# A change to a kernel

A Trainium2 kernel in Tile. Each change is traced through the code before it is run; then its result is given, and at the end why.

## The inputs

From the reference program:

~~~python
D_MODEL = 1024
BATCH = 1
SEQ = 512
DEPTH = 2
GRID_W = 64
CTX_LEN = 256
EPS = 1e-6
FOURIER_HEADS = 4
FOURIER_HEAD_DIM = D_MODEL // 8
FOURIER_WIDTH = FOURIER_HEADS * FOURIER_HEAD_DIM
HEAD_DIM = 64
N_Q_HEADS = (D_MODEL // 2) // HEAD_DIM
N_KV_HEADS = 2
GQA_GROUP = N_Q_HEADS // N_KV_HEADS
ATTN_WIDTH = N_Q_HEADS * HEAD_DIM
KV_WIDTH = N_KV_HEADS * HEAD_DIM
Q_END = FOURIER_WIDTH + ATTN_WIDTH
IN_WIDTH = Q_END + 2 * KV_WIDTH
MIX_WIDTH = FOURIER_WIDTH + ATTN_WIDTH
WINDOW = 128
BLOCK = 128
ROPE_THETA = 10000.0
POOL_WINDOWS = (2, 4, 8, 16)
POOL_GROUP = D_MODEL // len(POOL_WINDOWS)
FFN_HIDDEN = ((-(-8 * D_MODEL // 3)) + 255) // 256 * 256
N_EVEN = (DEPTH + 1) // 2
N_ODD = DEPTH // 2
kernel_name = "hybrid_fourier_window_pool_dit"
_drawn_inputs = setup_inputs
def setup_inputs(seed: int = 0) -> dict:
    key = jax.random.key(seed)
    ks = jax.random.split(key, 18)
    f32 = jnp.float32
    def nrm(k, shape, s=1.0):
        return s * jax.random.normal(k, shape, f32)
    return {
        'x': nrm(ks[0], (BATCH, SEQ, D_MODEL)),
        'c': nrm(ks[1], (BATCH, D_MODEL)),
        'ctx': nrm(ks[2], (BATCH, CTX_LEN, D_MODEL)),
        'c_ctx': nrm(ks[3], (D_MODEL,)),
        'ada_w': nrm(ks[4], (DEPTH, D_MODEL, 6 * D_MODEL), 0.5 * D_MODEL ** -0.5),
        'ada_b': nrm(ks[5], (DEPTH, 6 * D_MODEL), 0.02),
        'norm_mix_g': 1.0 + nrm(ks[6], (DEPTH, D_MODEL), 0.05),
        'norm_ffn_g': 1.0 + nrm(ks[7], (DEPTH, D_MODEL), 0.05),
        'mix_in_w': nrm(ks[8], (N_EVEN, D_MODEL, IN_WIDTH), D_MODEL ** -0.5),
        'mix_out_w': nrm(ks[9], (N_EVEN, MIX_WIDTH, D_MODEL), MIX_WIDTH ** -0.5),
        'attn_sink': nrm(ks[10], (N_EVEN, N_Q_HEADS), 0.5),
        'pool_w': nrm(ks[11], (N_ODD, len(POOL_WINDOWS), POOL_GROUP, POOL_GROUP), POOL_GROUP ** -0.5),
        'pool_scale': 1.0 + nrm(ks[12], (N_ODD, D_MODEL), 0.1),
        'ffn_w1': nrm(ks[13], (DEPTH, D_MODEL, FFN_HIDDEN), D_MODEL ** -0.5),
        'ffn_w3': nrm(ks[14], (DEPTH, D_MODEL, FFN_HIDDEN), D_MODEL ** -0.5),
        'ffn_w2': nrm(ks[15], (DEPTH, FFN_HIDDEN, D_MODEL), FFN_HIDDEN ** -0.5),
        'final_g': 1.0 + nrm(ks[16], (D_MODEL,), 0.05),
    }
def setup_inputs(seed=0):
    import zlib
    import numpy as np
    out = dict(_drawn_inputs(seed))
    spreads = {}
    factors = {'ctx': 3.798, 'norm_mix_g': 3.625, 'norm_ffn_g': 2.669, 'attn_sink': 8.0}
    for name, (base, spread) in spreads.items():
        noise = np.random.default_rng([zlib.crc32(name.encode()), seed]).standard_normal(out[name].shape)
        drawn = base * np.exp(spread * noise) if base else spread * noise
        out[name] = __import__('jax').numpy.asarray(drawn.astype(out[name].dtype))
    for name, factor in factors.items():
        out[name] = (out[name] * factor).astype(out[name].dtype)
    return out
~~~

## The kernel

This version passes the check below.

~~~python
from contextlib import ExitStack
import concourse.bass as bass
import concourse.tile as tile
from concourse import mybir
from concourse.masks import make_identity
from concourse._compat import with_exitstack
F32 = mybir.dt.float32
F32R = mybir.dt.float32r
BF16 = mybir.dt.bfloat16
AF = mybir.ActivationFunctionType
ALU = mybir.AluOpType
AX = mybir.AxisListType
PSUM = bass.MemoryType.PSUM
P = 128
T = 512
L = 256
KT = 8
D = 1024
NHID = 22
GROUPS = [(0, 8), (8, 8), (16, 6)]
EPS = 1e-6
WINS = (2, 4, 8, 16)
NEG = -1e38
TC_ARGS = {}
@with_exitstack
def kernel_body(
    ctx: ExitStack,
    tc: tile.TileContext,
    xT: bass.AP,
    cond: bass.AP,
    condR: bass.AP,
    ctxT: bass.AP,
    adaP: bass.AP,
    adaR: bass.AP,
    adaB: bass.AP,
    gains: bass.AP,
    sink: bass.AP,
    wa: bass.AP,
    wf: bass.AP,
    wo: bass.AP,
    wp: bass.AP,
    w1: bass.AP,
    w3: bass.AP,
    w2a: bass.AP,
    w2b: bass.AP,
    rope: bass.AP,
    dft: bass.AP,
    band: bass.AP,
    outT: bass.AP,
):
    nc = tc.nc
    cp = ctx.enter_context(tc.tile_pool(name="cp", bufs=1))
    wp_ = ctx.enter_context(tc.tile_pool(name="wp", bufs=3))
    pb = ctx.enter_context(tc.tile_pool(name="pb", bufs=2))
    mm = ctx.enter_context(tc.tile_pool(name="mm", bufs=3, space=PSUM))
    fl = ctx.enter_context(tc.tile_pool(name="fl", bufs=1, space=PSUM))
    ss = ctx.enter_context(tc.tile_pool(name="ss", bufs=2, space=PSUM))
    def act(out, in_, func=AF.Copy, **kw):
        return nc.scalar.activation(out=out, in_=in_, func=func, **kw)
    def f32(ap):
        return ap.bitcast(F32)
    def big(name):
        return pb.tile([P, 4, T], F32R, tag="b8", bufs=4, name=name)
    def pick(pool, tag):
        return pb if tag == "tmp" else pool
    cond_sb = cp.tile([P, KT, 2], F32, name="cond_sb")
    nc.sync.dma_start(out=cond_sb, in_=cond)
    h = cp.tile([P, KT, T], F32, name="h")
    for i in range(4):
        nc.sync.dma_start(out=h[:, 2 * i:2 * i + 2, :], in_=xT[:, 2 * i:2 * i + 2, :])
    adaB_sb = cp.tile([P, 2, 48], F32, name="adaB_sb")
    nc.sync.dma_start(out=adaB_sb, in_=adaB)
    g_sb = cp.tile([P, 6, KT], F32, name="g_sb")
    nc.sync.dma_start(out=g_sb, in_=gains)
    sink_sb = cp.tile([P, 8], F32, name="sink_sb")
    nc.sync.dma_start(out=sink_sb, in_=sink)
    ones = cp.tile([P, P], F32, name="ones")
    nc.vector.memset(ones, 1.0)
    eps = cp.tile([P, 1], F32, name="eps")
    nc.vector.memset(eps, EPS)
    ident = cp.tile([P, P], F32, name="ident")
    make_identity(nc, ident)
    identb = cp.tile([P, P], BF16, name="identb")
    nc.vector.tensor_copy(identb, ident)
    mask_f = wp_.tile([P, 2, P], F32, tag="whi", bufs=3, name="mask_f")
    nc.vector.memset(mask_f, 0.0)
    nc.gpsimd.affine_select(out=mask_f[:, 0, :], in_=mask_f[:, 0, :], pattern=[[1, P]],
                            compare_op=ALU.is_ge, fill=NEG, base=0, channel_multiplier=-1)
    nc.gpsimd.affine_select(out=mask_f[:, 1, :], in_=mask_f[:, 1, :], pattern=[[-1, P]],
                            compare_op=ALU.is_ge, fill=NEG, base=0, channel_multiplier=1)
    mask = cp.tile([P, 2, P], BF16, name="mask")
    nc.vector.tensor_copy(mask, mask_f)
    nsink = cp.tile([P, 8], F32, name="nsink")
    nc.vector.tensor_scalar_mul(nsink, sink_sb, -1.0)
    condB = cp.tile([P, D], F32, name="condB")
    def raw_tile(n, name):
        return wp_.tile([P, n], F32, tag="raw", bufs=4, name=name)
    alt = {"pool": None}
    class Stream:
        def __init__(self, units, LD=4, LS=2):
            self.units, self.LD, self.LS, self.raw, self.ready, self.used = units, LD, LS, [], [], 0
        def load(self, n):
            while len(self.raw) < min(n, len(self.units)):
                src, m = self.units[len(self.raw)]
                self.raw.append(raw_tile(m, "w_r"))
                nc.sync.dma_start(out=self.raw[-1], in_=src)
        def fill(self, used):
            while len(self.ready) < min(used + self.LS, len(self.units)):
                k = len(self.ready)
                self.load(k + 1)
                n = self.units[k][1]
                pool, t = (wp_, "") if alt["pool"] is None or k % 2 == 0 else (alt["pool"], "2")
                hi = pool.tile([P, n], F32R, tag="whi" + t, bufs=3, name="w_h")
                act(hi, self.raw[k])
                lo = pool.tile([P, n], F32R, tag="wlo" + t, bufs=3, name="w_l")
                nc.vector.tensor_tensor(lo, self.raw[k], f32(hi), op=ALU.subtract)
                self.ready.append((hi, lo))
            self.load(used + self.LD)
        def get(self):
            self.used += 1
            self.fill(self.used)
            return self.ready[self.used - 1]
        def peek(self, n):
            self.load(self.used + n + 1)
            return self.raw[self.used + n]
    def passes(acc, w, m, start, stop):
        (wh, wl), (mh, ml) = w, m
        nc.tensor.matmul(acc, wh, mh, start=start, stop=False)
        nc.tensor.matmul(acc, wl, mh, start=False, stop=False)
        nc.tensor.matmul(acc, wh, ml, start=False, stop=stop)
    def ada_load(src, alloc):
        units = []
        for u in range(4):
            units.append(alloc())
            nc.sync.dma_start(out=units[-1], in_=src[:, 2 * u:2 * u + 2, :].rearrange("p k c -> p (k c)"))
        return units
    def ada_cols(rows, ps2, nt, ncond):
        for t in range(nt):
            nc.tensor.transpose(ps2[:, t * P:(t + 1) * P], rows[:, t * P:(t + 1) * P], ident)
        red = cp.tile([P, nt, ncond], F32, tag=f"adared{nt}", bufs=2, name="red")
        v = ps2.rearrange("p (t g c) -> p t c g", t=nt, g=4, c=32)[:, :, 0:ncond, :]
        nc.vector.tensor_reduce(out=red, in_=v, op=ALU.add, axis=AX.X)
        return red
    ada = [cp.tile([P, 48], F32, name=f"ada{l}") for l in range(2)]
    class AdaCols:
        def __init__(self, blocks):
            self.tasks = [(l, t) for l, t0 in blocks for t in range(t0, t0 + 8)]
            self.raw, self.done = [], 0
        def load(self, n):
            while len(self.raw) < min(n, len(self.tasks)):
                l, t = self.tasks[len(self.raw)]
                self.raw.append(raw_tile(1024, "ada_r"))
                nc.sync.dma_start(out=self.raw[-1], in_=adaR[48 * l + t])
        def step(self, ahead=1):
            if self.done == len(self.tasks):
                return
            self.load(self.done + 1)
            (l, t), r = self.tasks[self.done], self.raw[self.done]
            nc.vector.scalar_tensor_tensor(out=r, in0=r, scalar=1.0, in1=condB, op0=ALU.mult, op1=ALU.mult,
                                           accum_out=ada[l][:, t:t + 1])
            self.done += 1
            if t % 8 == 7:
                c = slice(t - 7, t + 1)
                nc.vector.tensor_tensor(ada[l][:, c], ada[l][:, c], adaB_sb[:, l, c], op=ALU.add)
            self.load(self.done + ahead)
    class Norm:
        def __init__(self, pool, n, warm_at=1, sq=("tmp", 8, "tmp", 8), eng=None, direct=1, pool_at=()):
            self.pool_at = pool_at
            self.pool, self.n, self.warm_at, self.sq, self.eng = pool, n, warm_at, sq, eng
            self.nacc, self.parts = KT - direct, []
        def add(self, kt, src):
            sq, n = self.sq, self.n
            s = pick(self.pool, sq[0] if kt else sq[2]).tile([P, n], F32, tag=sq[0] if kt else sq[2], bufs=sq[1] if kt else sq[3], name="sq")
            if kt in self.pool_at:
                nc.gpsimd.tensor_tensor(s, src, src, op=ALU.mult)
            else:
                act(s, src, AF.Square)
            if kt == self.warm_at:
                warm = cp.tile([P, 1], F32, tag="warm", bufs=2, name="warm")
                act(warm, s[:, 0:1], AF.Sqrt)
            if kt == 0 or kt >= self.nacc:
                self.parts.append(s)
            else:
                (self.eng or nc.vector).tensor_tensor(self.parts[0], self.parts[0], s, op=ALU.add)
        def rstd_cols(self, ps=None):
            if ps is None:
                ps = mm.tile([P, 512], F32, tag="mm", name="nrm_ps")
            nb = self.n // P
            for m, src_ in enumerate(self.parts):
                for b in range(nb):
                    nc.tensor.matmul(ps[:, b:b + 1], src_[:, b * P:(b + 1) * P], ones[:, 0:1],
                                     start=(m == 0 and b == 0), stop=(m == len(self.parts) - 1 and b == nb - 1))
            std = cp.tile([P, nb], F32, tag="stdc", bufs=2, name="std")
            act(std, ps[:, 0:nb], AF.Sqrt, scale=1.0 / D, bias=eps)
            rs = cp.tile([P, nb], F32, tag="stdc", bufs=2, name="rs")
            nc.vector.reciprocal(out=rs, in_=std)
            return rs
        def rstd(self, evac=False, banks=None):
            n, nb = self.n, self.n // P
            R = 32 * nb
            ps = banks[0] if banks else mm.tile([P, 512], F32, tag="mm", name="nrm_ps")
            for m, src_ in enumerate(self.parts):
                for b in range(nb):
                    nc.tensor.matmul(ps[32 * b:32 * b + 32, 0:P], ones[:, 0:32], src_[:, b * P:(b + 1) * P],
                                     start=(m == 0), stop=(m == len(self.parts) - 1), tile_position=(0, 32 * b))
            std = cp.tile([P, P], F32, tag="std", bufs=2, name="std")
            act(std[:R], ps[:R, 0:P], AF.Sqrt, scale=1.0 / D, bias=eps[:R])
            rs = cp.tile([P, P], F32, tag="std", bufs=2, name="rs")
            nc.vector.reciprocal(out=rs[:R], in_=std[:R])
            bc = banks[1] if banks else mm.tile([P, 512], F32, tag="mm", name="bc_ps")
            for b in range(nb):
                nc.tensor.matmul(bc[:, b * P:(b + 1) * P], ident[:R, 32 * b:32 * b + 1].broadcast_to([R, P]),
                                 rs[:R], start=True, stop=True)
            if not evac:
                return bc[:, :n]
            rstd = self.pool.tile([P, n], F32, tag="Uh" if n == T else "gr", bufs=1, name="rstd")
            act(rstd, bc[:, :n])
            return rstd
    class Lead:
        def __init__(self, l, A, alloc, wb):
            self.l, self.A, self.alloc, self.hs = l, A, alloc, []
            self.wb = [wb[:, 0:P], wb[:, P:2 * P]]
        def shift(self, m, raw):
            for k in range(KT):
                b, r = ada[self.l][:, 24 + k:25 + k], raw[:, k * P:(k + 1) * P]
                if k == 0:
                    nc.vector.tensor_scalar_mul(self.wb[m], r, b)
                else:
                    nc.vector.scalar_tensor_tensor(out=self.wb[m], in0=r, scalar=b, in1=self.wb[m], op0=ALU.mult,
                                                   op1=ALU.add)
        def add(self, kt):
            hi, lo = self.alloc(kt, 0), self.alloc(kt, 1)
            scaled(h[:, kt, :], self.A[:, kt:kt + 1], hi, lo)
            self.hs.append((hi, lo))
        def product(self):
            for m in range(2):
                self.shift(m, ws.peek(m))
            ws_ = [ws.get() for _ in range(2)]
            self.hp = ss.tile([P, 1024], F32, tag="s", name="h_ps")
            for kt in range(KT):
                s_ = slice(kt * P, (kt + 1) * P)
                for m, w in enumerate(ws_):
                    passes(self.hp[:, m * 512:(m + 1) * 512], (w[0][:, s_], w[1][:, s_]), self.hs[kt], kt == 0,
                           kt == KT - 1)
            ps = mm.tile([P, 512], F32, tag="mm", name="sh_ps")
            for m in range(2):
                nc.tensor.matmul(ps[:, m:m + 1], self.wb[m], ones[:, 0:1], start=True, stop=True)
            b = cp.tile([P, 2], F32, tag="lb", bufs=1, name="lb")
            act(b, ps[:, 0:2])
            self.b = b
        def result(self, rstd, sf):
            rb = sf("rb")
            act(rb, rstd)
            rstd = rb
            z1 = sf("z1")
            nc.vector.tensor_tensor(z1, self.hp[:, 0:512], rstd, op=ALU.mult)
            si = sf("si")
            act(si, z1, AF.Silu, bias=self.b[:, 0:1])
            z3 = sf("z3")
            nc.vector.tensor_tensor(z3, self.hp[:, 512:1024], rstd, op=ALU.mult)
            av = sf("av")
            nc.vector.scalar_tensor_tensor(out=av, in0=z3, scalar=self.b[:, 1:2], in1=si, op0=ALU.add, op1=ALU.mult)
            return av
    def scaled(h_, a, hi, lo):
        act(hi, h_, scale=a)
        nc.vector.scalar_tensor_tensor(out=lo, in0=h_, scalar=a, in1=f32(hi), op0=ALU.mult, op1=ALU.subtract)
    def norm_apply(pool, src, n, rstd, A, B, hi, lo, late=None):
        u = pb.tile([P, n], F32, tag="tmp", bufs=8, name="nrm_u")
        nc.vector.scalar_tensor_tensor(out=u, in0=src, scalar=A, in1=rstd, op0=ALU.mult, op1=ALU.mult)
        act(hi, u, AF.Identity, bias=B)
        if late:
            late()
        def low():
            nc.vector.scalar_tensor_tensor(out=lo, in0=u, scalar=B, in1=f32(hi), op0=ALU.add, op1=ALU.subtract)
        if late is None:
            low()
        return low
    def scale_cols(l, t0, gi, name):
        a = cp.tile([P, KT], F32, name=name)
        nc.vector.scalar_tensor_tensor(out=a, in0=ada[l][:, t0:t0 + KT], scalar=1.0, in1=g_sb[:, gi, :],
                                       op0=ALU.add, op1=ALU.mult)
        return a
    def ffn_units(l):
        u = []
        for gi, (j0, nj) in enumerate(GROUPS):
            for j in range(j0, j0 + nj):
                u += [(w1[l, j], 1024), (w3[l, j], 1024)]
            u += [(w2a[l, gi, dt] if gi < 2 else w2b[l, dt], nj * P) for dt in range(KT)]
        return u
    def wo_unit(dt, half):
        return wo[dt][:, half * 512:half * 512 + 512], 512
    ws = Stream([(wf[i], 1024) for i in range(4)] + [wo_unit(dt, half) for half in range(2) for dt in range(KT)]
                + ffn_units(0) + [(wp[0], 1024), (wp[1], 1024)] + ffn_units(1))
    with ExitStack() as es:
        pa = es.enter_context(tc.tile_pool(name="pa", bufs=1))
        pt = es.enter_context(tc.tile_pool(name="pt", bufs=2))
        def sl(name, n=512, dt=F32, tag="tmp", bufs=8):
            return pick(pt, tag).tile([P, n], dt, tag=tag, bufs=bufs, name=name)
        condS = sl("condS", n=256, tag="gr", bufs=1).rearrange("p (k c) -> p k c", k=KT)
        nc.vector.memset(condS, 0.0)
        act(condS[:, :, 0:2], cond_sb, AF.Silu)
        warm = cp.tile([P, 1], F32, tag="warm", bufs=2, name="warm")
        act(warm, ones[:, 0:1], AF.Sqrt)
        nx = Norm(pt, T, warm_at=None, direct=KT, pool_at=(1, 4))
        for k in range(KT):
            nx.add(k, h[:, k, :])
        xn = []
        s1 = ss.tile([P, 1024], F32, tag="s", name="s_kv")
        s2 = ss.tile([P, 1024], F32, tag="s", name="s_cx")
        rstd_x = nx.rstd(banks=(s1[:, 0:512], s2[:, 0:512]))
        ctx_sb = [sl("ctx_sb", tag="ft", bufs=4) for _ in range(4)]
        ctx_v = [ctx_sb[k // 2][:, (k % 2) * L:(k % 2 + 1) * L] for k in range(KT)]
        XH, XL = [[big(n) for _ in range(2)] for n in ("XH", "XL")]
        perm_sb = pa.tile([P, P], F32, name="perm_sb")
        St = sl("St", tag="Ul", bufs=1)
        misc = s2[:, 512:1024]
        mcols, nu = [], [0]
        def unit():
            nu[0] += 1
            return raw_tile(512, "ada_q") if nu[0] % 3 == 0 else sl("ada_q", tag="q", bufs=8)
        adau = []
        def ada_rows(units, ps, n):
            for u, r in enumerate(units):
                for k in range(2):
                    kt = 2 * u + k
                    g = kt % 4
                    nc.tensor.matmul(ps[32 * g:32 * g + 32, :], condS[:, kt, :], r[:, k * n:(k + 1) * n],
                                     start=(kt < 4), stop=(kt >= 4), tile_position=(0, 32 * g))
        def mod_rows(kt):
            ada_rows(adau[kt], misc[:, 0:256], 256)
            rows = sl("rows", n=256)
            act(rows, misc[:, 0:256])
            return rows
        def mod_cols(kt, rows):
            red = ada_cols(rows, misc[:, 256:512], 2, 2)
            m = cp.tile([P, 2, 2], F32, name=f"mcol{kt}")
            b = adaB_sb[:, 0, kt:kt + 9:8]
            nc.vector.tensor_tensor(m, red, b.unsqueeze(2).broadcast_to([P, 2, 2]), op=ALU.add)
            a = cp.tile([P, 2], F32, name=f"acol{kt}")
            nc.vector.tensor_scalar(a, m[:, 1, :], 1.0, g_sb[:, 0, kt:kt + 1], op0=ALU.add, op1=ALU.mult)
            mcols.append((a, m))
        wkv = []
        war = []
        def load_kt(kt):
            raw = sl("wa_r", n=774, tag="d3", bufs=8)[:, 0:768]
            adau.append(ada_load(adaP[kt], unit))
            nc.sync.dma_start(out=raw, in_=wa[kt])
            war.append(raw)
        wsp = []
        def split_w(kt):
            raw = war[kt]
            wh = wp_.tile([P, 512], F32R, tag="whi", bufs=3, name="wa_h")
            act(wh, raw[:, 0:512])
            wl = wp_.tile([P, 512], F32R, tag="wlo", bufs=3, name="wa_l")
            nc.vector.tensor_tensor(wl, raw[:, 0:512], f32(wh), op=ALU.subtract)
            if kt % 2 == 0:
                wkv.append([sl("wkv", n=640, dt=F32R, tag="p", bufs=10) for _ in range(2)])
            kh, kl = [t[:, (kt % 2) * 256:(kt % 2) * 256 + 256] for t in wkv[-1]]
            act(kh, raw[:, 512:768])
            nc.vector.tensor_tensor(kl, raw[:, 512:768], f32(kh), op=ALU.subtract)
            wsp.append((wh, wl, kh, kl))
        def prep_x(kt):
            a, m = mcols[kt]
            xh, xl = XH[kt // 4][:, kt % 4, :], XL[kt // 4][:, kt % 4, :]
            norm_apply(pt, h[:, kt, :], T, rstd_x, a[:, 0:1], m[:, 0, 0:1], xh, xl)
            xn.append((xh, xl))
        def project_x(kt, tiles):
            wh, wl, kh, kl = wsp[kt]
            for j in tiles:
                if j < 2:
                    w = (kh[:, j * P:(j + 1) * P], kl[:, j * P:(j + 1) * P])
                else:
                    w = (wh[:, (j - 2) * P:(j - 1) * P], wl[:, (j - 2) * P:(j - 1) * P])
                passes(accs[j], w, xn[kt], kt == 0, kt == KT - 1)
        cn = []
        def prep_ctx(kt):
            a, m = mcols[kt]
            c = sl("cn", dt=F32R, tag="gf"[kt % 2], bufs=(2, 4)[kt % 2])
            ch, cl = c[:, 0:L], c[:, L:2 * L]
            norm_apply(pt, ctx_v[kt], L, rstd_c, a[:, 1:2], m[:, 0, 1:2], ch, cl)
            cn.append((ch, cl))
        def project_ctx(kt):
            for j in range(2):
                c0 = (kt % 2) * 256 + j * P
                w = [t[:, c0:c0 + P] for t in wkv[kt // 2]]
                passes(s2[:, j * L:(j + 1) * L], w, cn[kt], kt == 0 and j == 0, kt == KT - 1 and j == 1)
        dh, dl = [], []
        def dft_constants():
            for c0, n in ((0, 772), (772, 774)):
                dr = raw_tile(n, "dft_r")
                nc.sync.dma_start(out=dr, in_=dft[:, c0:c0 + n])
                a = sl("dh", n=774, dt=F32R, tag="d3", bufs=8)
                act(a[:, :n], dr)
                b = sl("dl", n=774, dt=F32R, tag="d3", bufs=8)
                nc.vector.tensor_tensor(b[:, :n], dr, f32(a[:, :n]), op=ALU.subtract)
                dh.append(a)
                dl.append(b)
        acol = AdaCols([(0, 16), (0, 24), (0, 32)])
        for kt in range(3):
            load_kt(kt)
        split_w(0)
        mod_cols(0, mod_rows(0))
        prep_x(0)
        split_w(1)
        accs = [s1[:, 0:512], s1[:, 512:1024]]
        accs += [mm.tile([P, 512], F32, tag="mm", name=f"q_ps{j}") for j in range(3)]
        accs.append(fl.tile([P, 512], F32, tag="fl", name="q_ps3"))
        rows = mod_rows(1)
        for kt in range(KT):
            if kt + 3 < KT:
                load_kt(kt + 3)
            project_x(kt, (0,))
            if kt + 1 < KT:
                mod_cols(kt + 1, rows)
                prep_x(kt + 1)
            project_x(kt, (1, 2, 3))
            if kt + 2 < KT:
                rows = mod_rows(kt + 2)
                split_w(kt + 2)
            if kt == 3:
                for i in range(4):
                    nc.sync.dma_start(out=ctx_sb[i], in_=ctxT[:, 2 * i:2 * i + 2, :].rearrange("p k t -> p (k t)"))
                nc.sync.dma_start(out=perm_sb, in_=rope[:, 0:P])
                nc.sync.dma_start(out=St, in_=rope[:, P + 512:P + 1024])
                nc.sync.dma_start(out=condB, in_=condR)
                act(condB, condB, AF.Silu)
            if kt == 5:
                ncx = Norm(pt, L, sq=("g", 2, "f", 4))
                for k in range(KT):
                    ncx.add(k, ctx_v[k])
            project_x(kt, (4, 5))
            if kt == 6:
                Ct = sl("Ct", tag="Uh", bufs=1)
                nc.sync.dma_start(out=Ct, in_=rope[:, P:P + 512])
                rstd_c = ncx.rstd(evac=True, banks=(misc[:, 0:128], misc[:, 256:512]))
                for k in range(3):
                    prep_ctx(k)
                dft_constants()
                ws.fill(0)
        KH = [sl(f"KH{i}", n=774, dt=F32R, tag="d3", bufs=8) for i in range(2)]
        KL = [sl(f"KL{i}", n=774, dt=F32R, tag="d3", bufs=8) for i in range(2)]
        QS = [sl(f"QS{i}", dt=F32R, tag="q", bufs=8) for i in range(8)]
        VS = pa.tile([P, 6, 2, 64], F32, name="VS")
        def take(src, sw):
            r0 = sl("r_0", n=640, tag="p", bufs=10)[:, 0:512]
            act(r0, src)
            return r0, sw
        def swap(r0, sw):
            nc.tensor.matmul(sw, perm_sb, r0, start=True, stop=True)
            t1 = sl("r_t1")
            nc.gpsimd.tensor_tensor(t1, r0, Ct, op=ALU.mult)
            return t1, sw
        def rot(t1, sw):
            t2 = sl("r_t2")
            nc.vector.tensor_tensor(t2, sw, St, op=ALU.mult)
            r = sl("r_r")
            nc.vector.tensor_tensor(r, t1, t2, op=ALU.add)
            return r
        def split_k(src, c0, n):
            for kv in range(2):
                a, b = slice(64 * kv, 64 * kv + 64), slice(64 - 64 * kv, 128 - 64 * kv)
                act(KH[kv][a, c0:c0 + n], src[a, :])
                nc.vector.tensor_tensor(KL[kv][a, c0:c0 + n], src[a, :], f32(KH[kv][a, c0:c0 + n]), op=ALU.subtract)
                act(KH[kv][b, c0:c0 + n], src[a, :])
                act(KL[kv][b, c0:c0 + n], f32(KL[kv][a, c0:c0 + n]))
        def split_q(j, r):
            for kv in range(2):
                a, b = slice(64 * kv, 64 * kv + 64), slice(64 - 64 * kv, 128 - 64 * kv)
                q = QS[4 * kv + j]
                act(q[a, :], r[a, :])
                nc.vector.tensor_tensor(q[b, :], r[a, :], f32(q[a, :]), op=ALU.subtract)
        def values(c, v, vp):
            n = v.shape[-1] // P
            for b in range(n):
                nc.tensor.transpose(vp[:, b * P:(b + 1) * P], v[:, b * P:(b + 1) * P], ident)
            act(VS[:, c:c + n, :, :].rearrange("p b k d -> p (b k d)"), vp)
        qps = accs[2:]
        k0 = take(s1[:, 0:512], s1[:, 0:512])
        q3 = take(qps[3], None)
        vt = [sl("vt"), sl("vt", n=L)]
        for k in range(2):
            prep_ctx(k + 3)
            project_ctx(k)
        k0 = swap(*k0)
        q0 = take(qps[0], qps[0])
        act(vt[0], s1[:, 512:1024])
        for k in range(2, KT):
            if k + 3 < KT:
                prep_ctx(k + 3)
            project_ctx(k)
            if k == 4:
                kr = rot(*k0)
                split_k(kr, 0, 512)
        q0 = swap(*q0)
        q1 = take(qps[1], qps[1])
        q2 = take(qps[2], qps[2])
        def dcon(t, c0, n, rows=P):
            return (dh[t][:rows, c0:c0 + n], dl[t][:rows, c0:c0 + n])
        CD, SD = dcon(0, 0, P), dcon(0, P, P)
        CE = [dcon(0, 256 + 258 * i, 258) for i in range(2)]
        SO = [dcon(1, 258 * i, 258) for i in range(2)]
        RW = dcon(1, 516, 258, rows=2)
        us = []
        def fourier_in(i):
            w = ws.get()
            fp = fl.tile([P, 512], F32, tag="fl", name="f_ps")
            for kt in range(KT):
                s_ = slice(kt * P, (kt + 1) * P)
                passes(fp, (w[0][:, s_], w[1][:, s_]), xn[kt], kt == 0, kt == KT - 1)
                if kt == KT - 1:
                    us.append(sl("f_sb", tag="f", bufs=4))
                    act(us[-1], fp)
                yield
        def fourier_dft(i):
            f = us[i]
            U = sl("U", n=514, tag="ft", bufs=4)
            nc.vector.memset(U[:, 257:259], 0.0)
            nc.vector.tensor_copy(U[:, 0:257:256], f[:, 0:257:256])
            nc.vector.tensor_tensor(U[:, 1:256], f[:, 1:256], f[:, 511:256:-1], op=ALU.add)
            nc.vector.tensor_tensor(U[:, 259:514], f[:, 1:256], f[:, 511:256:-1], op=ALU.subtract)
            uh = sl("Uh", n=514, dt=F32R, tag="Uh", bufs=1)
            act(uh, U)
            ul = sl("Ul", n=514, dt=F32R, tag="Ul", bufs=1)
            nc.vector.tensor_tensor(ul, U, f32(uh), op=ALU.subtract)
            yield
            gp = fl.tile([P, 512], F32, tag="fl", name="g_ps")
            for b in range(4):
                c0 = (0, 128, 258, 386)[b]
                passes(gp[:, b * P:(b + 1) * P], (uh[:, c0:c0 + P], ul[:, c0:c0 + P]), CD if b < 2 else SD, True, True)
            gh = sl("gh", dt=F32R, tag="g", bufs=2)
            gl = sl("gl", dt=F32R, tag="g", bufs=2)
            act(gh, gp)
            nc.vector.tensor_tensor(gl, gp, f32(gh), op=ALU.subtract)
            yield
            ep = fl.tile([P, 512], F32, tag="fl", name="e_ps")
            passes(ep[0:2, 384:512], (uh[:, 256:258], ul[:, 256:258]), CD, True, True)
            rr = sl("rr", n=256, dt=F32R, tag="gr", bufs=1)
            rh, rl = rr[:, 0:P], rr[:, P:256]
            act(rh[0:2], ep[0:2, 384:512])
            nc.vector.tensor_tensor(rl[0:2], ep[0:2, 384:512], f32(rh[0:2]), op=ALU.subtract)
            for b in range(2):
                c = slice(b * P, (b + 1) * P)
                passes(ep[:, 0:258], (gh[:, c], gl[:, c]), CE[b], b == 0, False)
            passes(ep[:, 0:258], (rh[0:2], rl[0:2]), RW, False, True)
            e = sl("e_sb", n=258, tag="ft", bufs=4)
            act(e, ep[:, 0:258])
            yield
            op = fl.tile([P, 512], F32, tag="fl", name="o_ps")
            for b in range(2):
                c = slice((2 + b) * P, (3 + b) * P)
                passes(op[:, 0:258], (gh[:, c], gl[:, c]), SO[b], b == 0, b == 1)
            y = sl("y_sb", tag="ft", bufs=4)
            nc.vector.tensor_tensor(y[:, 0:256], e[:, 0:256], op[:, 0:256], op=ALU.subtract)
            nc.vector.tensor_tensor(y[:, 511:255:-1], e[:, 1:257], op[:, 1:257], op=ALU.add)
            act(YH[:, i, :], y)
            nc.gpsimd.tensor_tensor(YL[:, i, :], y, f32(YH[:, i, :]), op=ALU.subtract)
            yield
        mixed = []
        def blocks(i):
            return [b for b in (i - 1, i, i + 1) if 0 <= b < 4]
        def scores(i, jp, s_, st):
            kv, j = s_ % 2, 2 * jp + s_ // 2
            nb, b0 = len(blocks(i)), blocks(i)[0]
            lo_, hi_ = 512 - nb * P, 768
            nm, sm, Ps = st
            c1 = 2 * kv + s_ // 2
            q = QS[4 * kv + j][:, i * P:(i + 1) * P]
            sp = ss.tile([P, 1024], F32, tag="s", name="s_ps")
            for c, (k0, n) in ((lo_, (b0 * P, nb * P)), (512, (512, 256))):
                nc.tensor.matmul(sp[:, c:c + n], q, KH[kv][:, k0:k0 + n], start=True, stop=False)
                nc.tensor.matmul(sp[:, c:c + n], q, KL[kv][:, k0:k0 + n], start=False, stop=(c == 512))
            masks = [(b, 0 if b < i else 1) for b in blocks(i) if b != i]
            for mi, (b, which) in enumerate(masks):
                c = lo_ + (b - b0) * P
                nc.tensor.matmul(sp[:, c:c + P], identb, mask[:, which, :], start=False,
                                 stop=(mi == len(masks) - 1))
            mx = sl("mx", n=1, tag="mx", bufs=4)
            nc.vector.tensor_reduce(out=mx, in_=sp[:, lo_:hi_], op=ALU.max, axis=AX.X)
            nc.vector.tensor_scalar(nm[:, c1:c1 + 1], mx, -0.125, nsink[:, 4 * kv + j:4 * kv + j + 1],
                                    op0=ALU.mult, op1=ALU.min)
            p = sl("p", n=640, tag="p", bufs=10)
            act(p[:, :hi_ - lo_], sp[:, lo_:hi_], AF.Exp, scale=0.125, bias=nm[:, c1:c1 + 1],
                accum_out=sm[:, c1:c1 + 1])
            Ps[c1] = p
        def recip(jp, nm, sm):
            d4 = sl("d4", n=4, tag="d4", bufs=2)
            nc.vector.tensor_tensor(d4.rearrange("p (k j) -> p k j", k=2), nm.rearrange("p (k j) -> p k j", k=2),
                                    sink_sb.rearrange("p (k j) -> p k j", k=2)[:, :, 2 * jp:2 * jp + 2], op=ALU.add)
            e4 = sl("e4", n=4, tag="e4", bufs=2)
            act(e4, d4, AF.Exp)
            s4 = sl("s4", n=4, tag="s4", bufs=2)
            nc.vector.tensor_tensor(s4, sm, e4, op=ALU.add)
            r4 = sl("r4", n=4, tag="r4", bufs=4)
            nc.vector.reciprocal(out=r4, in_=s4)
            return r4
        def attn_out(i, jp, st):
            kbs = blocks(i) + [4, 5]
            N = len(kbs)
            nm, sm, Ps = st
            def turn(n):
                tp = mm.tile([P, 512], F32, tag="mm", name="t_ps")
                for c in range(4):
                    nc.tensor.transpose(tp[:, c * P:(c + 1) * P], Ps[c][:, n * P:(n + 1) * P], ident)
                th = sl("th")
                act(th, tp)
                return th
            ops = mm.tile([P, 512], F32, tag="mm", name="pv_ps")
            th = turn(0)
            r4 = recip(jp, nm, sm)
            for n in range(N):
                nxt = turn(n + 1) if n + 1 < N else None
                for kv in range(2):
                    nc.tensor.matmul(ops[64 * kv:64 * kv + 64, 0:256], VS[:, kbs[n], kv, :],
                                     th[:, 256 * kv:256 * kv + 256], start=(n == 0), stop=(n == N - 1),
                                     tile_position=(0, 64 * kv))
                th = nxt
                yield
            rp = mm.tile([P, 512], F32, tag="mm", name="rb_ps")
            for j in range(2):
                for kv in range(2):
                    c = 2 * kv + j
                    nc.tensor.matmul(rp[64 * kv:64 * kv + 64, j * P:(j + 1) * P],
                                     r4[:, c:c + 1].broadcast_to([P, 64]), ident, start=True, stop=True,
                                     tile_position=(0, 64 * kv))
            rb = sl("rb")[:, 0:256]
            act(rb, rp[:, 0:256])
            o = sl("o")[:, 0:256]
            nc.vector.tensor_tensor(o, ops[:, 0:256], rb, op=ALU.mult)
            ov = o.rearrange("p (j t) -> p j t", j=2)
            oh = OH[:, 2 * jp:2 * jp + 2, i * P:(i + 1) * P]
            act(oh, ov)
            nc.vector.tensor_tensor(OL[:, 2 * jp:2 * jp + 2, i * P:(i + 1) * P], ov, f32(oh), op=ALU.subtract)
            yield
        def mix_part(dt, half, mh, ml):
            w = ws.get()
            acc = (fl if half == 0 else mm).tile([P, 512], F32, tag="fl" if half == 0 else "mm", name="mo_ps")
            for k in range(4):
                s_ = slice(k * P, (k + 1) * P)
                passes(acc, (w[0][:, s_], w[1][:, s_]), (mh[:, k, :], ml[:, k, :]), k == 0, k == 3)
                if k == 3:
                    nc.vector.scalar_tensor_tensor(out=h[:, dt, :], in0=acc, scalar=ada[0][:, 16 + dt:17 + dt],
                                                   in1=h[:, dt, :], op0=ALU.mult, op1=ALU.add)
                yield
        def inputs():
            for n in range(4):
                yield from fourier_in(n)
        def dfts():
            for n in range(4):
                yield from fourier_dft(n)
        def mixes():
            for dt in range(KT):
                yield from mix_part(dt, 0, YH, YL)
        f_in, f_dft, f_mix = inputs(), dfts(), mixes()
        def run(gen, n):
            for _ in range(n):
                next(gen, None)
        def pinned(engine, f, *a):
            last = next(q for q in reversed(nc.cur_bb.bb.instructions) if q.engine == engine)
            with tc.issue_after(last):
                f(*a)
        def stats():
            return sl("nm", n=4, tag="nm", bufs=4), sl("sm", n=4, tag="sm", bufs=4), [None] * 4
        run(f_in, 4)
        kc = s2[:, 0:256]
        act(vt[1], s2[:, 256:512])
        split_k(kc, 512, 256)
        r = rot(*q0)
        split_q(0, r)
        q1 = swap(*q1)
        run(f_in, 4)
        vp = ss.tile([P, 1024], F32, tag="s", name="v_ps")
        values(0, vt[0], vp[:, 0:512])
        values(4, vt[1], vp[:, 512:768])
        run(f_in, 4)
        units = [(i, jp) for i in range(4) for jp in range(2)]
        st = stats()
        for s_ in range(4):
            scores(0, 0, s_, st)
            if s_ == 0:
                q2 = swap(*q2)
                split_q(1, rot(*q1))
            if s_ == 1:
                q3 = swap(q3[0], mm.tile([P, 512], F32, tag="mm", name="sw_ps"))
            if s_ > 1:
                split_q(s_, rot(*(q2, q3)[s_ - 2]))
            run(f_in, 3)
        ADA, DFT, MIX = (2, 2, 2, 2, 4, 4, 4, 4), (0, 5, 5, 6, 0, 0, 0, 0), (0, 0, 0, 0, 9, 9, 8, 6)
        def fill(u, n, N):
            def due(c):
                return c[u] * (n + 1) // N - c[u] * n // N
            if u == 0:
                run(f_in, 2)
            run(f_dft, due(DFT))
            run(f_mix, due(MIX))
            for _ in range(due(ADA)):
                pinned(mybir.EngineType.DVE, acol.step)
        for u, (i, jp) in enumerate(units):
            out = attn_out(i, jp, st)
            if u < 7:
                st = stats()
            for n in range(len(blocks(i)) + 2):
                if u < 7 and n < 4:
                    scores(*units[u + 1], n, st)
                next(out)
                fill(u, n, len(blocks(i)) + 2)
            if u == 0:
                run(f_in, 32)
                YH, YL, OH, OL = [big(n) for n in ("YH", "YL", "OH", "OL")]
            for _ in out:
                pass
        run(f_mix, 32)
        while acol.done < len(acol.tasks):
            acol.step()
        nrm = Norm(pt, T)
        Af = scale_cols(0, 32, 2, "Af0")
        lead = Lead(0, Af, lambda kt, m: sl("hA", n=(512, 640)[m], dt=F32R, tag="qp"[m], bufs=(8, 10)[m])[:, 0:512],
                    sl("wb", tag="g", bufs=2))
        for dt in range(KT):
            for _ in mix_part(dt, 1, OH, OL):
                pass
            nrm.add(dt, h[:, dt, :])
            lead.add(dt)
        rstd = nrm.rstd()
        lead.product()
    pf = ctx.enter_context(tc.tile_pool(name="pf", bufs=2))
    alt["pool"] = pf
    def sf(name, n=512, dt=F32, tag="tmp", bufs=8):
        return pick(pf, tag).tile([P, n], dt, tag=tag, bufs=bufs, name=name)
    acol1 = AdaCols([(0, 40)] + [(1, 8 * k) for k in range(6)])
    def ffn(l, rstd, A, lead, each=None):
        nrm = Norm(pf, T)
        hn, late = [], []
        for kt in range(KT):
            if kt % 4 == 0:
                HH, HL = big("hnh"), big("hnl")
            hh, hl = HH[:, kt % 4, :], HL[:, kt % 4, :]
            late.append(norm_apply(pf, h[:, kt, :], T, rstd, A[:, kt:kt + 1], ada[l][:, 24 + kt:25 + kt], hh, hl,
                                   late[-1] if late else (lambda: None)))
            hn.append((hh, hl))
        late[-1]()
        for gi, (j0, nj) in enumerate(GROUPS):
            a = []
            for j in range(j0, j0 + nj):
                if j == 0:
                    av = lead.result(rstd, sf)
                else:
                    wA, wB = ws.get(), ws.get()
                    hp = ss.tile([P, 1024], F32, tag="s", name="h_ps")
                    for kt in range(KT):
                        s_ = slice(kt * P, (kt + 1) * P)
                        for m, w in enumerate((wA, wB)):
                            passes(hp[:, m * 512:(m + 1) * 512], (w[0][:, s_], w[1][:, s_]), hn[kt], kt == 0,
                                   kt == KT - 1)
                    si = sf("si")
                    act(si, hp[:, 0:512], AF.Silu)
                    av = sf("av")
                    nc.vector.tensor_tensor(av, si, hp[:, 512:1024], op=ALU.mult)
                ah, al = sf("ah", dt=F32R, tag="a", bufs=24), sf("al", dt=F32R, tag="a", bufs=24)
                act(ah, av)
                nc.vector.tensor_tensor(al, av, f32(ah), op=ALU.subtract)
                a.append((ah, al))
                if l == 0 and j > 1:
                    for _ in range(3):
                        acol1.step()
            for dt in range(KT):
                wh, wl = ws.get()
                acc = mm.tile([P, 512], F32, tag="mm", name="w2_ps")
                for j in range(nj):
                    s_ = slice(j * P, (j + 1) * P)
                    passes(acc, (wh[:, s_], wl[:, s_]), a[j], j == 0, j == nj - 1)
                nc.vector.scalar_tensor_tensor(out=h[:, dt, :], in0=acc, scalar=ada[l][:, 40 + dt:41 + dt],
                                               in1=h[:, dt, :], op0=ALU.mult, op1=ALU.add)
                if gi == len(GROUPS) - 1:
                    nrm.add(dt, h[:, dt, :])
                    if each:
                        each(dt)
        return nrm
    xs, A1, PX = [], [], []
    bh = pf.tile([P, 4, 536], F32R, tag="bh", bufs=1, name="bh")
    bl = pf.tile([P, 4, 16], F32R, tag="bl", bufs=1, name="bl")
    def pool_band_load(g):
        br = raw_tile(536, "band_r")
        nc.sync.dma_start(out=br, in_=band[:, 536 * g:536 * g + 536])
        act(bh[:, g, :], br)
        for c, o in ((0, 0), (8, 384)):
            nc.vector.tensor_tensor(bl[:, g, c:c + 8], br[:, o:o + 8], f32(bh[:, g, o:o + 8]), op=ALU.subtract)
    pw, shift = [], []
    def pool_shift(u):
        raw = ws.peek(2)
        w = sf("wsh")
        for q in range(2):
            s_ = w[:, q * 256:q * 256 + 256]
            for k in range(2):
                kt = 4 * u + 2 * q + k
                b, r = ada[1][:, kt:kt + 1], raw[:, q * 512 + k * 256:q * 512 + k * 256 + 256]
                if k == 0:
                    nc.vector.tensor_scalar_mul(s_, r, b)
                else:
                    nc.vector.scalar_tensor_tensor(out=s_, in0=r, scalar=b, in1=s_, op0=ALU.mult, op1=ALU.add)
        shift.append(w)
    def pool_in(kt):
        if kt == 0:
            A1.append(scale_cols(1, 8, 1, "Am1"))
        if kt % 4 == 0:
            PX.append((big("pxh"), big("pxl")))
        xs.append([t[:, kt % 4, :] for t in PX[-1]])
        scaled(h[:, kt, :], A1[0][:, kt:kt + 1], *xs[-1])
        if kt < 4:
            pool_band_load(kt)
        if kt in (5, 6):
            pool_shift(kt - 5)
    nrm = ffn(0, rstd, Af, lead, pool_in)
    rs_c = nrm.rstd_cols()
    G1 = cp.tile([P, KT], F32, name="G1")
    nc.vector.tensor_tensor(G1, ada[1][:, 16:24], g_sb[:, 5, :], op=ALU.mult)
    nrm = Norm(pf, T, sq=("sq", 4, "sqa", 1), eng=nc.gpsimd, direct=4)
    spans = ((0, 0, 256, 0, 0, 0), (3, 256, 512, 136, 504, 8), (1, 120, 264, 392, 0, 0), (2, 248, 392, 392, 0, 0))
    def pool_z(g):
        if g % 2 == 0:
            pw.append(ws.get())
        wph, wpl = pw[-1]
        zp = ss.tile([P, 1024], F32, tag="s", name="z_ps")
        zs = []
        for half in range(2):
            for b in range(2 * half, 2 * half + 2):
                acc = zp[:, b * 256:(b + 1) * 256]
                for k in range(2):
                    c0 = (g % 2) * 512 + k * 256
                    w = (wph[:, c0:c0 + 256], wpl[:, c0:c0 + 256])
                    x_ = [t[:, b * P:(b + 1) * P] for t in xs[2 * g + k]]
                    passes(acc, x_, w, k == 0, k == 1)
            zh, zl = sf("zh", dt=F32R, tag="a", bufs=24), sf("zl", dt=F32R, tag="a", bufs=24)
            z = sf("z")
            for b in range(2 * half, 2 * half + 2):
                c = slice((b % 2) * 256, (b % 2) * 256 + 256)
                nc.vector.scalar_tensor_tensor(out=z[:, c], in0=zp[:, b * 256:(b + 1) * 256], scalar=rs_c[:, b:b + 1],
                                               in1=shift[g // 2][:, (g % 2) * 256:(g % 2) * 256 + 256],
                                               op0=ALU.mult, op1=ALU.add)
            act(zh, z)
            nc.vector.tensor_tensor(zl, z, f32(zh), op=ALU.subtract)
            zs.append((zh, zl))
        return zs
    def pool_band(g, zs):
        for t in range(2):
            dt = 2 * g + t
            acc = mm.tile([P, 512], F32, tag="mm", name="pl_ps")
            for b, t0, t1, o0, e0, eo in spans:
                zh, zl = [z_[:, (b % 2) * 256 + t * P:(b % 2) * 256 + t * P + P] for z_ in zs[b // 2]]
                bm = bh[:, g, o0:o0 + t1 - t0]
                nc.tensor.matmul(acc[:, t0:t1], zh, bm, start=(b == 0), stop=False)
                if b in (0, 3):
                    nc.tensor.matmul(acc[:, e0:e0 + 8], zh, bl[:, g, eo:eo + 8], start=False, stop=False)
                nc.tensor.matmul(acc[:, t0:t1], zl, bm, start=False, stop=(b == 2))
            nc.vector.scalar_tensor_tensor(out=h[:, dt, :], in0=acc, scalar=G1[:, dt:dt + 1],
                                           in1=h[:, dt, :], op0=ALU.mult, op1=ALU.add)
            nrm.add(dt, h[:, dt, :])
            lead.add(dt)
    Af1 = scale_cols(1, 32, 3, "Af1")
    lead = Lead(1, Af1, lambda kt, m: sf("hA", dt=F32R, tag="a", bufs=24), sf("wb", n=2 * P, tag="wb", bufs=1))
    for u in range(2):
        ps = mm.tile([P, 512], F32, tag="mm", name="wsh_ps")
        nc.tensor.matmul(ps, ones, shift[u], start=True, stop=True)
        shift[u] = sf("shift", tag="a", bufs=24)
        act(shift[u], ps)
    zg = pool_z(0)
    for g in range(4):
        zn = pool_z(g + 1) if g < 3 else None
        pool_band(g, zg)
        zg = zn
    rstd = nrm.rstd()
    lead.product()
    rstd = ffn(1, rstd, Af1, lead).rstd()
    for kt in range(KT):
        o = sf("fo")
        nc.vector.scalar_tensor_tensor(out=o, in0=h[:, kt, :], scalar=g_sb[:, 4, kt:kt + 1], in1=rstd,
                                       op0=ALU.mult, op1=ALU.mult)
        nc.sync.dma_start(out=outT[kt], in_=o)
def _host_layout(i):
    import numpy as np
    f = np.float32
    c_ = np.ascontiguousarray
    def kt_major(a):
        return c_(a.reshape(-1, P, a.shape[-1]).transpose(1, 0, 2))
    def unit(a):
        k, m = a.shape
        return c_(a.reshape(k // P, P, m // P, P).transpose(2, 1, 0, 3)).reshape(m // P, P, k)
    def cols(a):
        return c_(a.reshape(-1, P).T)
    o = {}
    o["xT"] = kt_major(i["x"][0].T)
    o["cond"] = c_(np.stack([cols(i["c"][0]), cols(i["c_ctx"])], axis=-1))
    o["condR"] = c_(np.broadcast_to(i["c"][0][None, :], (P, D)))
    o["ctxT"] = kt_major(i["ctx"][0].T)
    aw = i["ada_w"]
    a0 = aw[0].reshape(KT, P, 6144).transpose(1, 0, 2)
    o["adaP"] = c_(np.stack([np.concatenate(
        [a0[:, :, P * q:P * q + P], a0[:, :, 1024 + P * q:1024 + P * q + P]], axis=2) for q in range(KT)]))
    o["adaR"] = c_(aw.transpose(0, 2, 1)).reshape(96, P, D)
    o["adaB"] = c_(i["ada_b"].reshape(2, 48, P).transpose(2, 0, 1))
    o["gains"] = c_(np.stack([cols(i["norm_mix_g"][0]), cols(i["norm_mix_g"][1]), cols(i["norm_ffn_g"][0]),
                              cols(i["norm_ffn_g"][1]), cols(i["final_g"]), cols(i["pool_scale"][0])], axis=1))
    o["sink"] = c_(np.broadcast_to(i["attn_sink"][0][None, :], (P, 8)))
    w = i["mix_in_w"][0]
    qc = []
    for j in range(4):
        qc += [w[:, 512 + 64 * j:576 + 64 * j], w[:, 768 + 64 * j:832 + 64 * j]]
    o["wa"] = c_(np.concatenate(qc + [w[:, 1024:1152], w[:, 1152:1280]], axis=1)).reshape(KT, P, 768)
    o["wf"] = unit(w[:, 0:512])
    m = i["mix_out_w"][0]
    rows = [m[0:512]]
    for j in range(4):
        rows += [m[512 + 64 * j:576 + 64 * j], m[768 + 64 * j:832 + 64 * j]]
    o["wo"] = unit(np.concatenate(rows, axis=0))
    pw = i["pool_w"][0].reshape(2, 2, 2, P, 256)
    o["wp"] = c_(pw.transpose(0, 3, 1, 2, 4)).reshape(2, P, 1024)
    o["w1"] = c_(np.stack([unit(i["ffn_w1"][l]) for l in range(2)]))
    o["w3"] = c_(np.stack([unit(i["ffn_w3"][l]) for l in range(2)]))
    w2 = i["ffn_w2"]
    o["w2a"] = c_(np.stack([np.stack([unit(w2[l][1024 * g:1024 * g + 1024]) for g in range(2)]) for l in range(2)]))
    o["w2b"] = c_(np.stack([unit(w2[l][2048:]) for l in range(2)]))
    t = np.arange(T)
    inv = (f(10000.0) ** (-np.arange(16, dtype=f) / f(16))).astype(f)
    ang = np.concatenate([(t // 64).astype(f)[:, None] * inv[None], (t % 64).astype(f)[:, None] * inv[None]], axis=1)
    cosv, sinv = np.cos(ang).astype(f), np.sin(ang).astype(f)
    d = np.arange(P) % 64
    sign = np.where(d % 2 == 0, f(-1), f(1))
    perm = np.zeros((P, P), f)
    perm[np.arange(P), np.arange(P) ^ 1] = 1
    o["rope"] = c_(np.concatenate([perm, cosv[:, d // 2].T, sinv[:, d // 2].T * sign[:, None]], axis=1).astype(f))
    dd = np.outer(np.arange(P), np.arange(P)) % P
    cd, sd = np.cos(2 * np.pi * dd / P), np.sin(2 * np.pi * dd / P)
    nk = np.outer(np.arange(257), np.arange(258)) % T
    ce, so = np.cos(2 * np.pi * nk / T) / 256, np.sin(2 * np.pi * nk / T) / 256
    rw = np.zeros((P, 258))
    rw[0] = ce[256]
    o["dft"] = c_(np.concatenate([cd, sd, ce[0:P], ce[P:256], so[0:P], so[P:256], rw], axis=1).astype(f))
    bands = []
    for w_ in WINS:
        lo, hi = np.clip(t - w_ // 2, 0, T), np.clip(t + w_ // 2, 0, T)
        inside = (t[:, None] >= lo[None, :]) & (t[:, None] < hi[None, :])
        m_ = np.where(inside, 1.0 / (hi - lo)[None, :], 0.0) - np.eye(T)
        bands += [m_[0:128, 0:136], np.zeros((P, 120)), m_[384:512, 376:512], m_[128:256, 120:264]]
    o["band"] = c_(np.concatenate(bands, axis=1).astype(f))
    return o
def kernel(**inputs):
    import numpy as _np
    import concourse.bacc as _bacc
    import concourse.tile as _tile
    from concourse import mybir as _mybir
    from concourse.bass_utils import run_bass_kernel_spmd as _run
    host = _host_layout({k: _np.asarray(v) for k, v in inputs.items()})
    nc = _bacc.Bacc("TRN2", target_bir_lowering=False, num_devices=1)
    arrays, args = {}, []
    for name, a in host.items():
        arrays[f"in_{name}_dram"] = a
        args.append(nc.dram_tensor(f"in_{name}_dram", a.shape, _mybir.dt.from_np(a.dtype), kind="ExternalInput").ap())
    args.append(nc.dram_tensor("out_0_dram", (KT, P, T), _mybir.dt.from_np(_np.dtype("float32")),
                               kind="ExternalOutput").ap())
    with _tile.TileContext(nc, **TC_ARGS) as tc:
        kernel_body(tc, *args)
    r = _run(nc, [arrays], core_ids=[0])
    got = r.results[0]["out_0_dram"]
    return _np.ascontiguousarray(got.reshape(D, T).T).reshape(1, T, D)
~~~

## The check

Each version is built for the chip and then run in the instruction-level simulator with its race detector on. The run must end, and the outputs must be finite and agree with the reference within bounds. A version can fail by a data race, a semaphore race, a deadlock, NaN or inf, wrong values, a read of memory that it has not written, or a refusal by the build. The simulator fills memory that was never written with NaN and refuses most reads of bytes that still belong to an earlier tile. Tile gives a tile its slot at its first write; tiles of one tag take their slots in the order in which the code first writes them, while other ready work may be reordered; a deadlock over slots is found when the kernel is built.

## Change 1, to the kernel above

~~~diff
--- before.py
+++ after.py
@@ -66,14 +66,11 @@
     cond_sb = cp.tile([P, KT, 2], F32, name="cond_sb")
     nc.sync.dma_start(out=cond_sb, in_=cond)
     h = cp.tile([P, KT, T], F32, name="h")
-    for i in range(4):
-        nc.sync.dma_start(out=h[:, 2 * i:2 * i + 2, :], in_=xT[:, 2 * i:2 * i + 2, :])
     adaB_sb = cp.tile([P, 2, 48], F32, name="adaB_sb")
     nc.sync.dma_start(out=adaB_sb, in_=adaB)
     g_sb = cp.tile([P, 6, KT], F32, name="g_sb")
     nc.sync.dma_start(out=g_sb, in_=gains)
     sink_sb = cp.tile([P, 8], F32, name="sink_sb")
-    nc.sync.dma_start(out=sink_sb, in_=sink)
     ones = cp.tile([P, P], F32, name="ones")
     nc.vector.memset(ones, 1.0)
     eps = cp.tile([P, 1], F32, name="eps")
@@ -91,7 +88,6 @@
     mask = cp.tile([P, 2, P], BF16, name="mask")
     nc.vector.tensor_copy(mask, mask_f)
     nsink = cp.tile([P, 8], F32, name="nsink")
-    nc.vector.tensor_scalar_mul(nsink, sink_sb, -1.0)
     condB = cp.tile([P, D], F32, name="condB")
     def raw_tile(n, name):
         return wp_.tile([P, n], F32, tag="raw", bufs=4, name=name)
@@ -300,14 +296,11 @@
         nc.vector.memset(condS, 0.0)
         act(condS[:, :, 0:2], cond_sb, AF.Silu)
         warm = cp.tile([P, 1], F32, tag="warm", bufs=2, name="warm")
-        act(warm, ones[:, 0:1], AF.Sqrt)
+        act(warm, condS[:, 0, 0:1], AF.Sqrt, scale=0.0)
         nx = Norm(pt, T, warm_at=None, direct=KT, pool_at=(1, 4))
-        for k in range(KT):
-            nx.add(k, h[:, k, :])
         xn = []
         s1 = ss.tile([P, 1024], F32, tag="s", name="s_kv")
         s2 = ss.tile([P, 1024], F32, tag="s", name="s_cx")
-        rstd_x = nx.rstd(banks=(s1[:, 0:512], s2[:, 0:512]))
         ctx_sb = [sl("ctx_sb", tag="ft", bufs=4) for _ in range(4)]
         ctx_v = [ctx_sb[k // 2][:, (k % 2) * L:(k % 2 + 1) * L] for k in range(KT)]
         XH, XL = [[big(n) for _ in range(2)] for n in ("XH", "XL")]
@@ -344,6 +337,9 @@
         def load_kt(kt):
             raw = sl("wa_r", n=774, tag="d3", bufs=8)[:, 0:768]
             adau.append(ada_load(adaP[kt], unit))
+            if kt == 0:
+                for i in range(4):
+                    nc.sync.dma_start(out=h[:, 2 * i:2 * i + 2, :], in_=xT[:, 2 * i:2 * i + 2, :])
             nc.sync.dma_start(out=raw, in_=wa[kt])
             war.append(raw)
         wsp = []
@@ -398,9 +394,14 @@
         acol = AdaCols([(0, 16), (0, 24), (0, 32)])
         for kt in range(3):
             load_kt(kt)
+        nc.sync.dma_start(out=sink_sb, in_=sink)
+        mod_cols(0, mod_rows(0))
+        for k in range(KT):
+            nx.add(k, h[:, k, :])
+        rstd_x = nx.rstd(banks=(s1[:, 0:512], s2[:, 0:512]))
         split_w(0)
-        mod_cols(0, mod_rows(0))
         prep_x(0)
+        nc.vector.tensor_scalar_mul(nsink, sink_sb, -1.0)
         split_w(1)
         accs = [s1[:, 0:512], s1[:, 512:1024]]
         accs += [mm.tile([P, 512], F32, tag="mm", name=f"q_ps{j}") for j in range(3)]
~~~

### Trace

1. The hunks in order.
 - Setup: the four `xT` loads into `h` (tag in `cp`, SBUF) and the `sink` load into `sink_sb` go away.
 - `nsink` multiply goes away from setup.
 - The Sqrt warm-up reads `condS[:, 0, 0:1]` with `scale=0.0` instead of `ones`; the eight `nx.add` calls and `nx.rstd` leave their places (tag `tmp`, PSUM tag `s`).
 - `load_kt(0)` gains the four `h` loads between the `adaP` and `wa` loads.
 - After the three `load_kt` calls come: sink load, `mod_cols(0, mod_rows(0))`, squares, `rstd_x`, `split_w(0)`, `prep_x(0)`, `nsink`, `split_w(1)`.

2. Who writes `h` before its first read? The readers between the old and new place were only `nx.add(k, h[:, k, :])`, and those moved too. `load_kt(0)` runs i=0..3, covering kt 0-1, 2-3, 4-5, 6-7, all of `h`. The guard `kt == 0` fires once, so no later trip overwrites the residual. The squares follow all three `load_kt` calls in program order, and Tile tracks the DMA-to-ACT and DMA-to-GpSimd dependencies (k=1 and 4 run on GpSimd from SBUF, which is legal). Written first; closed.

3. `sink_sb` and `nsink`: the DMA precedes `nc.vector.tensor_scalar_mul(nsink, sink_sb, -1.0)`. The first reader of `nsink` is `scores`, and `sink_sb` is also read in `recip`, both after the projection loop. Closed.

4. Warm-up operand. `condS` is a rearranged view [P, 8, 32], so `condS[:, 0, 0:1]` is [P, 1], matching `warm`. Its bytes come from `memset` and then `act(condS[:, :, 0:2], cond_sb, AF.Silu)`. Could Sqrt receive a negative number? The Trainium skill's ScalarE page gives func(scale * in + bias); with scale 0 and a finite input the argument is zero of either sign, so the result is finite. `warm` has no reader. The value cannot reach an output.

5. Closure names: `prep_x` uses `rstd_x` and `mcols[0]`; both exist at `prep_x(0)`, as `mod_cols` appends and `rstd_x` is assigned two lines before. `mod_rows(0)` needs `adau[0]`, appended by `load_kt(0)`. `mod_cols` reads `adaB_sb` and `g_sb`, still loaded in setup.

6. Tag `tmp`, 8 slots. New first-write order: rows0, sq0..sq7, u0, rows1. Does this lock? With `direct=KT`, `nacc` is 0, so all eight squares are kept until the `rstd` matmuls. rows0 takes one slot, sq0..sq6 the other seven, and sq7 needs one of these eight released; rows0's release is enough. rows0's last reader is the second transpose in `ada_cols`, which needs only rows0 and `ident`; none of that waits on a square. Then `rstd` reads eight parts, releasing squares, and u0 takes one. u0 needs `rstd_x`, which needs no further `tmp` slot (`std`, `rs` are in `cp`). rows1 follows. No cycle.

7. Tags `q` and `raw`. `load_kt(0..2)` makes 12 units: numbers 3, 6, 9, 12 take `raw` (4 of 4), the other eight take `q` (8 of 8). The added DMAs use neither tag, so nothing on SP before the loop waits for a slot. `load_kt(3)` needs three `q` and one `raw`, which `mod_rows(0)` frees through units 1-4; it is called earlier still. Closed.

8. PSUM tag `s`, two slots. Now `s2` is written first, through `misc`, and `s1` next, by `rstd`. Two tiles share two slots, so either assignment fits. The next tile, `vp`, is first written after both tiles' readers except `rot(*k0)` and `split_k`, which also precede it. No tile of the tag is demanded while both are needed.

9. PSUM banks and bits. `ada_rows` writes `misc[:, 0:256]` with `start` on kt 0-3, one per quadrant, then accumulates kt 4-7. Transposes to `misc[:, 256:512]` of that bank come afterwards, when the group is complete. `rstd` uses the first bank of `s1` and of `s2`, separate from `misc`, so its `start` clears cannot reach the `ada` sums under the bank-by-quadrant zero region in the Trainium skill's PSUM page. `accs[0]` overwrites `s1[:, 0:512]` only after the `std` read, a tracked dependency. `rstd_x` stays in `s2[:, 0:512]` until `project_ctx`, after the last `prep_x`.

10. `split_w(0)` moved behind `mod_cols`. It takes `whi`, `wlo` and `p`, in unchanged order within each tag (`mask_f` first in `whi`). No stream use intervenes before `ws.fill(0)`. Tile sizes are unchanged, so space is unchanged.

11. Weighing: the riskiest new access is sq7 reusing rows0's slot; the transpose line in `ada_cols` releases it independently. The values computed are the same. No fault was found, and the forecast is a pass.

Verdict before the run: it passes the check (chance of passing: 93 in 100).

### Result

The version passed the check.

## Why change 1 passed

A near version was refused by the build:

~~~text
AssertionError: Valid range for Sqrt on the Scalar Engine is [0.0, 3.32306998946229e35], got -0.19537692
~~~

From that version to this one:

~~~diff
--- before.py
+++ after.py
@@ -297,5 +297,5 @@
         act(condS[:, :, 0:2], cond_sb, AF.Silu)
         warm = cp.tile([P, 1], F32, tag="warm", bufs=2, name="warm")
-        act(warm, condS[:, 0, 0:1], AF.Sqrt)
+        act(warm, condS[:, 0, 0:1], AF.Sqrt, scale=0.0)
         nx = Norm(pt, T, warm_at=None, direct=KT, pool_at=(1, 4))
         xn = []
~~~

The easiest place to break is the table warm-up. In the kernel before the change it was `act(warm, ones[:, 0:1], AF.Sqrt)`, and `memset(ones, 1.0)` protected it: the argument was always 1. The change makes it read `condS[:, 0, 0:1]`, which holds the output of `act(condS[:, :, 0:2], cond_sb, AF.Silu)`. Silu of a negative conditioning value is negative.

Without a scale, Sqrt takes that value itself. The near version has exactly that line, and its message reports a Sqrt argument of -0.19537692 against a lower limit of 0.0. The message does not name the instruction; this one is pinned by the one-line difference.

With `scale=0.0`, the ScalarE page's out = func(scale * in + bias) gives zero for every finite input, inside the limit, and no line reads this `warm`. The range rule comes from the message. The skill pages give no such limit for Sqrt, and what the chip would do with the negative argument is not run.

The other moves hold because `load_kt(0)` writes all of `h` before `nx.add(k, h[:, k, :])`, and the `sink` load comes before `nc.vector.tensor_scalar_mul(nsink, sink_sb, -1.0)`.

The trace in hindsight. The forecast was right. Step 4 decided it: it asked whether Sqrt could receive a negative number and closed that with scale 0, which is the fault the near version shows. The counts recheck: units 3, 6, 9 and 12 take `raw` and the other eight take `q`; rows0 and sq0 to sq6 fill the eight `tmp` slots; two `s` tiles fill two slots. Step 11 ranked the reuse of rows0's slot as riskiest, while the run beside this one points to the Sqrt operand. The pass settles the slot doubts of steps 6 to 8, which the build judges, and, for the simulator, the PSUM order of step 9.

To carry over. When a table warm-up is moved onto data that another activation wrote, check the sign of that data against the function's range even if the result is unread; here only `scale=0.0` keeps the Sqrt argument at zero.
